# A change to a kernel

A Trainium2 kernel in raw Bass. Each change is traced through the code before it is run; then its result is given, and at the end why.

## The inputs

From the reference program:

~~~python
D_MODEL = 1024
BATCH = 1
SEQ = 512
DEPTH = 1
HEAD_DIM = 64
A_Q_HEADS = 6
A_KV_HEADS = 2
A_GROUPS = A_Q_HEADS // A_KV_HEADS
B_Q_HEADS = 6
B_KV_HEADS = 2
B_GROUPS = B_Q_HEADS // B_KV_HEADS
M_HEADS = 4
N_MEM = 256
GRID_W = 64
Q_BLOCK = 128
WINDOW = 128
ROPE_THETA = 10000.0
N_BRANCHES = 3
N_EXPERTS = 32
TOP_K = 4
D_EXPERT = D_MODEL
SWIGLU_ALPHA = 1.702
SWIGLU_LIMIT = 7.0
MOE_BLOCK = 128
EPS = 1e-6
A_Q = A_Q_HEADS * HEAD_DIM
A_KV = A_KV_HEADS * HEAD_DIM
B_Q = B_Q_HEADS * HEAD_DIM
B_KV = B_KV_HEADS * HEAD_DIM
M_Q = M_HEADS * HEAD_DIM
GATE_W = N_BRANCHES * D_MODEL
IN_WIDTH = A_Q + 2 * A_KV + B_Q + 2 * B_KV + M_Q + GATE_W
kernel_name = "hybrid_gated_gqa_window_memory_moe_encoder"
_drawn_inputs = setup_inputs
def setup_inputs(seed: int = 0) -> dict:
    key = jax.random.key(seed)
    ks = jax.random.split(key, 24)
    f32 = jnp.float32
    w = lambda k, shape, fan_in: jax.random.normal(k, shape, f32) * fan_in ** -0.5
    gain = lambda k, shape: 1.0 + 0.02 * jax.random.normal(k, shape, f32)
    small = lambda k, shape, sc: sc * jax.random.normal(k, shape, f32)
    L = DEPTH
    return {
        "x": jax.random.normal(ks[0], (BATCH, SEQ, D_MODEL), f32),
        "mem": jax.random.normal(ks[1], (BATCH, N_MEM, D_MODEL), f32),
        "norm_mix": gain(ks[2], (L, D_MODEL)),
        "w_in": w(ks[3], (L, D_MODEL, IN_WIDTH), D_MODEL),
        "q_norm_a": gain(ks[4], (L, HEAD_DIM)),
        "k_norm_a": gain(ks[5], (L, HEAD_DIM)),
        "sink_b": small(ks[6], (L, B_Q_HEADS), 0.5),
        "norm_mem": gain(ks[7], (L, D_MODEL)),
        "w_mem_kv": w(ks[8], (L, D_MODEL, 2 * M_Q), D_MODEL),
        "w_branch_a": w(ks[9], (L, A_Q, D_MODEL), A_Q),
        "w_branch_b": w(ks[10], (L, B_Q, D_MODEL), B_Q),
        "w_branch_m": w(ks[11], (L, M_Q, D_MODEL), M_Q),
        "w_out": w(ks[12], (L, D_MODEL, D_MODEL), D_MODEL),
        "norm_ffn": gain(ks[13], (L, D_MODEL)),
        "w_router": w(ks[14], (L, D_MODEL, N_EXPERTS), D_MODEL),
        "b_router": small(ks[15], (L, N_EXPERTS), 0.01),
        "w_gate_up": w(ks[16], (L, N_EXPERTS, D_MODEL, 2 * D_EXPERT), D_MODEL),
        "b_gate_up": small(ks[17], (L, N_EXPERTS, 2 * D_EXPERT), 0.02),
        "w_down": w(ks[18], (L, N_EXPERTS, D_EXPERT, D_MODEL), D_EXPERT),
        "b_down": small(ks[19], (L, N_EXPERTS, D_MODEL), 0.02),
        "norm_final": gain(ks[20], (D_MODEL,)),
    }
def setup_inputs(seed=0):
    import zlib
    import numpy as np
    out = dict(_drawn_inputs(seed))
    spreads = {}
    factors = {'norm_mix': 3.018,
     'q_norm_a': 6.422,
     'k_norm_a': 7.023,
     'sink_b': 61.576,
     'norm_mem': 5.471,
     'b_gate_up': 18.361,
     'b_down': 21.312,
     'norm_final': 8.678,
     'norm_ffn': 4.428,
     'b_router': 6.634}
    for name, (base, spread) in spreads.items():
        noise = np.random.default_rng([zlib.crc32(name.encode()), seed]).standard_normal(out[name].shape)
        drawn = base * np.exp(spread * noise) if base else spread * noise
        out[name] = __import__('jax').numpy.asarray(drawn.astype(out[name].dtype))
    for name, factor in factors.items():
        out[name] = (out[name] * factor).astype(out[name].dtype)
    return out
~~~

## The kernel

This version passes the check below. Parts that the changes do not touch are left out, as marked.

~~~python
from contextlib import ExitStack
import numpy as np
import concourse.bass as bass
from concourse import mybir
ALU = mybir.AluOpType
ACT = mybir.ActivationFunctionType
AX_X = mybir.AxisListType.X
F32 = mybir.dt.float32
F32R = mybir.dt.float32r
BF16 = mybir.dt.bfloat16
I32 = mybir.dt.int32
U32 = mybir.dt.uint32
P = 128
D = 1024
SEQ = 512
TB = SEQ // P
KD = D // P
N_MEM = 256
# ... lines 19 to 25 left out
SCALE = HD ** -0.5
MASKED = -1e30
N_EXP = 32
TOP_K = 4
ALPHA = 1.702
LIMIT = 7.0
SLOTS = 96
# ... lines 33 to 36 left out
CHOICES = TB * TOP_K
# ... lines 38 to 41 left out
COLS = 512
UNIT = KD * COLS
W_ROPE = 4 * TB * HD
def constants():
# ... lines 46 to 63 left out
    before = (p[:, None] < p[None, :]).astype(np.float32)
    counter = np.broadcast_to(p[None, :].astype(np.float32), (P, P))
# ... lines 66 to 69 left out
class Tally:
    def __init__(self, eng, sem, start=0):
        self.eng, self.sem, self.n = eng, sem, start
# ... lines 73 to 75 left out
    def link(self, ins):
        self.inc(ins)
        self.eng.wait_ge(self.sem, self.n)
def encoder_kernel(nc, x, mem, norm_mix, w_in, q_norm_a, k_norm_a, sink_b, norm_mem, w_mem_kv,
# ... lines 80 to 82 left out
    with ctx:
        KIB = 1024
        base = -(-nc.sbuf_base // 32) * 32
        ctx.enter_context(nc.sbuf_tensor("whole_sbuf", [P, (nc.sbuf_usable_end - base - 64) // 4], F32))
        def sb(name, shape, dt, at):
            return nc.alloc_sbuf_tensor_at(name, shape, dt, offset=base + at)
        def sem(name):
            return ctx.enter_context(nc.semaphore(name))
# ... lines 91 to 126 left out
        def small(name, shape, dt):
            nonlocal at
            t = sb(name, shape, dt, at)
            size = int(np.prod(shape[1:])) * (2 if dt == BF16 else 4)
            at += -(-size // 32) * 32
            return t
# ... lines 133 to 144 left out
        head_max = small("head_max", [P, 2, TB], F32)
        neg_max = small("neg_max", [P, 2, TB], F32)
        row_sum = small("row_sum", [P, 2, TB], F32)
# ... lines 148 to 154 stand in the diff
        cols = sb("cols", [P, 8], F32, 206 * KIB + 1024)
        ident_b = sb("ident_b", [P, P], BF16, 206 * KIB + 1056)
        ones = sb("ones", [P, P], F32, 206 * KIB + 1312)
        at = 112 * KIB
        x2_t = small("x2_t", [P, KD, P], F32)
        router_w = small("router_w", [P, KD, N_EXP], F32)
        router_g = small("router_g", [P, KD, N_EXP], F32)
        router_b = small("router_b", [P, N_EXP], F32)
        before = small("before", [P, P], F32)
        logits = small("logits", [P, TB, N_EXP], F32)
# ... lines 165 to 168 left out
        top_e = small("top_e", [P, TB, TOP_K], F32)
        top_sum = small("top_sum", [P, TB], F32)
        top_inv = small("top_inv", [P, TB], F32)
        one_hot = small("one_hot", [P, TB, N_EXP, TOP_K], F32)
        place_hot = sb("place_hot", [P, TB, N_EXP, TOP_K], F32, 112 * KIB)
        chosen = small("chosen", [P, TB, N_EXP], F32)
        chosen_sum = small("chosen_sum", [P, TB + 1, N_EXP], F32)
        count_gt = small("count_gt", [P, MOST_BLOCKS, N_EXP], F32)
        blocks = small("blocks", [P, N_EXP], F32)
        blocks_end = small("blocks_end", [P, 3, N_EXP], F32)
        blocks_start = small("blocks_start", [P, 3, N_EXP], F32)
# ... lines 180 to 182 left out
        place = small("place", [P, TB, N_EXP], F32)
# ... lines 184 to 187 left out
        dest_vals = small("dest_vals", [P, CHOICES, 2], F32)
        rank_0 = small("rank_0", [P, TB], F32)
        slot_hot_0 = small("slot_hot_0", [P, TB, SLOTS], F32)
        assert at <= 128 * KIB
# ... lines 192 to 197 stand in the diff
        h_w = [sb(f"h_w{i}", [P, 2 * D], F32R, at * KIB) for i, at in enumerate((0, 8, 16, 24, 128, 136, 112, 120))]
        xt_hi = sb("xt_hi", [P, KD, SLOTS], F32R, 160 * KIB)
        xt_lo = sb("xt_lo", [P, KD, SLOTS], F32R, 163 * KIB)
        xg = [sb(f"xg{i}", [SLOTS, D], F32, (166 + 4 * i) * KIB) for i in range(2)]
        at_hi = sb("at_hi", [P, KD, SLOTS], F32R, 174 * KIB)
        at_lo = sb("at_lo", [P, KD, SLOTS], F32R, 177 * KIB)
        sg_sb = sb("sg_sb", [SLOTS, D], F32, 180 * KIB)
        act_sb = sb("act_sb", [SLOTS, D], F32, 184 * KIB)
        y_sb = sb("y_sb", [SLOTS, D], F32, 188 * KIB)
# ... lines 207 to 209 left out
        mark_act = small("mark_act", [1, 1], F32)
        mark_pool = small("mark_pool", [1, 1], F32)
        y_gate = small("y_gate", [SLOTS, 2], F32)
# ... lines 213 to 215 left out
        slot_gates = small("slot_gates", [SLOTS, NJ], F32)
        no_rows = small("no_rows", [SLOTS, 1], I32)
        gather_row = small("gather_row", [SLOTS, 2], I32)
# ... lines 219 to 225 stand in the diff
        xf = sb("xf", [P, TB, D], F32, 96 * KIB)
# ... lines 227 to 232 stand in the diff
        x_in = [sem(f"x_in{t}") for t in range(TB)]
        mem_in = sem("mem_in")
        const_in = sem("const_in")
# ... lines 236 to 316 left out
        slots_ready = sem("slots_ready")
        xg_in = [sem(f"xg_in{i}") for i in range(2)]
        x_ps = sem("x_ps")
# ... lines 320 to 326 stand in the diff
        gs_ready = sem("gs_ready")
        act_ready = sem("act_ready")
        at_ps = sem("at_ps")
# ... lines 330 to 332 left out
        gate_kept = sem("gate_kept")
        added = sem("added")
        marked = sem("marked")
        rows_kept = sem("rows_kept")
        xf_in = [sem(f"xf_in{t}") for t in range(TB)]
        fgain_in = sem("fgain_in")
        fsq_done = sem("fsq_done")
# ... lines 340 to 366 left out
        BANK = [0 if u == 3 else 4 * (u % 2) for u in range(18)]
# ... lines 368 to 399 left out
        WIDTH = {"m": N_MEM, "a": SEQ, "b": 3 * P}
        PAIRS = (GROUPS, M_HEADS // 2, GROUPS)
# ... lines 402 to 427 left out
        def _(sp):
# ... lines 429 to 443 left out
            for h in range(8):
                gain = q_norm_a if h < N_Q else k_norm_a
                sp.dma_start(head_gain[:, h, :], gain.to_broadcast([P, HD])).then_inc(rope_in, 16)
            sp.dma_start(sinks[:], sink_b.to_broadcast([P, N_Q])).then_inc(rope_in, 16)
# ... lines 448 to 453 left out
            sp.dma_start(ffn_gain[:], norm_ffn.to_broadcast([P, D])).then_inc(router_in, 16)
            sp.wait_ge(gemm_ps, GEMMS[16])
            sp.dma_start(router_w[:], w_router[0].rearrange("(k p) e -> p k e", p=P)).then_inc(router_in, 16)
            sp.dma_start(router_b[:], b_router.to_broadcast([P, N_EXP])).then_inc(router_in, 16)
# ... lines 458 to 473 left out
            sp.dma_start(h2_rows[SEQ:SEQ + SLOTS, :], x[0, 0:SLOTS, :]).then_inc(rows_out, 16)
# ... lines 475 to 486 left out
            with sp.Fori(0, pairs_but_one) as i:
                for b in range(2):
                    e_gu = sp.value_load(job_table[0:1, 0, bass.ds(i * 2 + b + 1, 1)], min_val=0, max_val=N_EXP - 1)
                    e_dn = sp.value_load(job_table[0:1, 0, bass.ds(i * 2 + b, 1)], min_val=0, max_val=N_EXP - 1)
# ... lines 491 to 496 left out
            e_last = [sp.value_load(job_table[0:1, 0, bass.ds(pairs_but_one * 2 + b, 1)], min_val=0, max_val=N_EXP - 1) for b in range(2)]
            for p in range(PARTS + DN_PARTS):
# ... lines 499 to 501 left out
                    load_gu(e_last[1], m, p)
                else:
# ... lines 504 to 510 stand in the diff
                sp.wait_ge(out_ready, t + 1)
                sp.dma_start(out[0, t * P:(t + 1) * P, :], xf[:, t, :]).then_inc(out_done, 16)
            sp.wait_ge(out_done, 16 * TB)
        @block.scalar
        def _(act):
# ... lines 516 to 518 left out
            act.dma_start(counter[:], fixed[:, P:2 * P]).then_inc(const_in, 16)
            act.dma_start(cols[:], fixed[:, 2 * P:2 * P + 8]).then_inc(const_in, 16)
            for n in range(2):
                for k in range(n * KD // 2, (n + 1) * KD // 2):
                    act.wait_ge(tr_ps, k + 1)
                    nc.scalar.activation(h_hi[:, k, :], ps[:, k, :], ACT.Identity, scale=gains[:, k:k + 1]).then_inc(h_hi_done, 1)
                split_high(act, 0, (n,))
            for t in range(TB):
                act.wait_ge(x_in[t], 16)
                nc.scalar.activation(x_squares[:, t, :], x_sb[:, t, :], ACT.Square, accum_out=row_ss[:, t:t + 1]).then_inc(sq_done, 1)
            split_high(act, 1)
            act.wait_ge(mem_in, 16 * MB)
            for t in range(MB):
                nc.scalar.activation(mem_squares[:, t, :], mem_sb[:, t, :], ACT.Square,
                                     accum_out=row_ss[:, 4 + t:5 + t]).then_inc(sq_done, 1)
            act.wait_ge(ms_ready, 1)
            nc.scalar.activation(row_rt[:, 0:6], row_ms[:, 0:6], ACT.Sqrt).then_inc(rt_ready, 1)
            act.wait_ge(rstd_ready, 1)
            def take_mem():
                for q in range(KD // 2):
                    act.wait_ge(tr_ps, KD + q + 1)
                    for k in (2 * q, 2 * q + 1):
                        ins = nc.scalar.activation(mem_hi[:, k, :], ps[:, 4 + q, (k % 2) * N_MEM:(k % 2 + 1) * N_MEM], ACT.Identity,
                                                   scale=gains[:, KD + k:KD + k + 1])
# ... lines 543 to 558 left out
            nc.scalar.activation(head_rt[:], head_ss[:], ACT.Sqrt).then_inc(rt_ready, 1)
# ... lines 560 to 563 left out
            def prepare(b):
                for j in range(PAIRS[b]):
                    act.wait_ge(qk_ps, PREP_BANKS[b] + j + 1)
                    nc.scalar.activation(q_t[0:HD, j, :], ps[0:HD, 4 + j, :], ACT.Copy).then_inc(qk_low, 1)
                act.wait_ge(qk_ps, PREP_BANKS[b + 1])
                nc.scalar.activation(k_t[:], ps[:, 4 + PAIRS[b], :], ACT.Copy).then_inc(qk_low, 1)
            def exps(n):
                kind = HEADS[n][0]
                w = WIDTH[kind]
                for half in range(2):
                    act.wait_ge(max_ready, 2 * n + half + 1)
                    for qb in range(2 * half, 2 * half + 2):
                        if n:
                            act.wait_ge(pt_ps, TB * (n - 1) + qb + 1)
                        nc.scalar.activation(probs[:, qb, 0:w], ps[:, qb, 0:w], ACT.Exp, bias=neg_max[:, n % 2, qb:qb + 1],
                                             scale=SCALE, accum_out=row_sum[:, n % 2, qb:qb + 1]).then_inc(exp_done, 1)
# ... lines 580 to 593 left out
            def take_y(n):
                half, chunk = HEADS[n][2:]
                act.wait_ge(y_ps, n + 1)
                nc.scalar.activation(y_t[HD * half:HD * (half + 1), chunk, :], ps[HD * half:HD * (half + 1), 6 + n % 2, :],
                                     ACT.Copy).then_inc(y_done, 1)
# ... lines 599 to 618 left out
            nc.scalar.activation(y_hi[:], y_t[:], ACT.Copy).then_inc(y_hi_done, 1)
            def take_merged(ks):
                for k in ks:
                    act.wait_ge(mt_ps, k + 1)
                    nc.scalar.activation(h_hi[:, k, :], ps[:, k, :], ACT.Copy).then_inc(m_hi_done, 1)
            for i in range(6):
                g = 4 + 2 * i
                for t in range(TB):
# ... lines 627 to 629 left out
                    nc.scalar.activation(gate_sb[:, t, :], ps[:, t, :], ACT.Sigmoid, scale=row_rstd[:, t:t + 1]).then_inc(gate_done, 1)
# ... lines 631 to 635 left out
            def square(t):
# ... lines 637 to 639 left out
                nc.scalar.activation(ps[:, 2:4, :], x2[:, t, :].rearrange("p (a n) -> p a n", a=2), ACT.Square,
                                     accum_out=row_ss[:, t:t + 1]).then_inc(sq2_done, 1)
            def root(t):
                act.wait_ge(ms2_ready, t + 1)
                nc.scalar.activation(row_rt[:, t:t + 1], row_ms[:, t:t + 1], ACT.Sqrt).then_inc(rt2_ready, 1)
            def take_x2(t):
# ... lines 646 to 648 left out
                nc.scalar.activation(x2_t[:, 4:8, :], ps[:, 1, :].rearrange("p (k m) -> p k m", k=4),
                                     ACT.Copy).then_inc(x2t_a, 1)
            def moe_high(i, m):
# ... lines 652 to 654 left out
                nc.scalar.activation(h_w[m % H_SLOTS][:], a_w[m % A_SLOTS][:], ACT.Copy).then_inc(wh_done, 1)
# ... lines 656 to 664 left out
            for t in range(TB):
                act.wait_ge(top_ready, t + 1)
                nc.scalar.activation(top_e[:, t, :], top_v[:, t, 0:TOP_K], ACT.Exp, bias=top_neg[:, t:t + 1],
                                     accum_out=top_sum[:, t:t + 1]).then_inc(top_exp, 1)
            def of_two_banks(n):
# ... lines 670 to 677 stand in the diff
            def take_act(j):
                act.wait_ge(at_ps, j + 1)
                nc.scalar.activation(at_hi[:].rearrange("p (h k) m -> p h (k m)", h=2), of_two_banks(6), ACT.Copy).then_inc(at_hi_done, 1)
            def sigmoid(j, between=None):
                nc.scalar.activation(sg_sb[:].rearrange("p (h n) -> p h n", h=2), ps[0:SLOTS, 0:2, :], ACT.Relu, bias=limits[0:SLOTS, 0:1],
                                     scale=-1.0).then_inc(under_limit, 1)
# ... lines 684 to 686 left out
                nc.scalar.activation(sg_sb[:], sg_sb[:], ACT.Sigmoid, bias=limits[0:SLOTS, 1:2], scale=-ALPHA).then_inc(sg_ready, 1)
            def keep_gate(j, b):
                nc.scalar.activation(y_gate[:, b:b + 1], slot_gates[:, bass.ds(j, 1)], ACT.Copy).then_inc(gate_kept, 1)
            def take_y(j, b):
                act.wait_ge(gate_kept, j + 1)
                act.wait_ge(added, j * 16 + 16)
                nc.scalar.activation(y_sb[:].rearrange("p (h n) -> p h n", h=2), ps[0:SLOTS, 4:6, :], ACT.Copy,
                                     scale=y_gate[:, b:b + 1]).then_inc(y_ready, 1)
            for m in (3, 4, 5):
                moe_high(0, m)
            act.wait_ge(limits_ready, 1)
            nc.scalar.activation(mark_act[:], ones[0:1, 0:1], ACT.Copy).then_inc(y_ready, 1)
# ... lines 699 to 706 stand in the diff
                    name_gu(1)
                if p == KD - 1:
                    wait_part(act, 0, KD - 1)
# ... lines 710 to 713 left out
            with act.Fori(0, pairs_but_one) as i:
                for b in range(2):
                    j = i * 2 + b
                    for p in range(PARTS):
# ... lines 718 to 720 left out
                            wait_part(act, i, stream(b, p))
                            sigmoid(j + 1)
                        if p == KD + 1:
# ... lines 724 to 730 stand in the diff
                    take_y(j, b)
            for p in range(KD):
                if p == 2:
                    take_act(pairs_but_one * 2)
                if p == KD - 1:
                    wait_part(act, pairs_but_one, stream(0, p))
# ... lines 737 to 757 stand in the diff
            pool.dma_start(band[:, 0:2, :], fixed[:, 3 * P + 8:5 * P + 8].rearrange("p (a n) -> p a n", a=2)).then_inc(band_in, 16)
            pool.dma_start(ident_b[:], fixed[:, 0:P]).then_inc(band_in, 16)
# ... lines 760 to 766 stand in the diff
                    pool.dma_start(bias_f[N_EXP * g:N_EXP * (g + 1), :], bias).then_inc(bias_in, 16)
                pool.wait_ge(bias_in, 48 * (n + 1))
                def to_parts(rows):
                    step.link(nc.gpsimd.tensor_copy(part[rows, :], bias_f[rows, :]))
                def take_off(rows):
                    step.link(nc.gpsimd.tensor_tensor(bias_f[rows, :], bias_f[rows, :], part[rows, :], ALU.subtract))
# ... lines 773 to 779 left out
            def mark(n):
                pool.wait_ge(marked, n)
                nc.gpsimd.tensor_tensor(mark_sb[:], ones[0:1, 0:1], ones[0:1, 0:1], ALU.mult).then_inc(marked, 1)
            def keep_row(row, j):
                nc.gpsimd.tensor_tensor(row, slot_rows[:, bass.ds(j, 1)], no_rows[:], ALU.add).then_inc(rows_kept, 1)
            def gather(s, rows):
                nc.gpsimd.indirect_dma_start(out=xg[s][:], out_offset=None, in_=h2_rows,
                                             in_offset=bass.IndirectOffsetOnAxis(ap=rows, axis=0)).then_inc(xg_in[s], 16)
            def add_rows(s):
                nc.gpsimd.indirect_dma_start(out=x_rows, out_offset=bass.IndirectOffsetOnAxis(ap=sum_row[:, s:s + 1], axis=0),
                                             in_=y_sb[:], in_offset=None, compute_op=ALU.add).then_inc(added, 16)
            pool.dma_start(x_rows[SEQ:SEQ + SLOTS, :], x[0, 0:SLOTS, :]).then_inc(added, 16)
# ... lines 792 to 798 left out
            for g in range(3):
                nc.gpsimd.memset(expert_gu[N_EXP * g:N_EXP * g + 1, :], 1.0).then_inc(first_expert, 1)
# ... lines 801 to 808 left out
            nc.gpsimd.tensor_tensor(job_vals[:, :, 1, :], job_hots[:], spread(dest_vals[:, :, 1], NJ), ALU.mult).then_inc(vals_ready, 1)
# ... lines 810 to 813 left out
            keep_row(gather_row[:, 0:1], 2)
            pool.wait_ge(rows_kept, 1)
            gather(0, gather_row[:, 0:1])
            pairs_but_one = pool.value_load(job_table[0:1, 1, 1:2], min_val=MIN_PAIRS - 1, max_val=NJ // 2 - 1)
            def scatter(j, b):
                pool.wait_ge(y_ready, j + 2)
                pool.wait_ge(added, j * 16 + 16)
                mark(j * 3 + 4)
                add_rows(b)
            with pool.Fori(0, pairs_but_one) as i:
                for b in range(2):
                    j = i * 2 + b
                    pool.wait_ge(x_ps, j + 2)
                    mark(j * 3 + 2)
                    keep_row(gather_row[:, 1 - b:2 - b], j + 3)
                    keep_row(sum_row[:, b:b + 1], j)
                    pool.wait_ge(rows_kept, j * 2 + 3)
# ... lines 831 to 844 stand in the diff
            step = Tally(dve, dve_chain)
            dve.wait_ge(tr_ps_gain, 1)
            nc.vector.tensor_copy(gains[:], ps[:, 0, 0:3 * KD]).then_inc(gains_ready, 1)
            dve.wait_ge(gains_ready, 1)
            for n in range(2):
                for k in range(n * KD // 2, (n + 1) * KD // 2):
                    dve.wait_ge(h_hi_done, k + 1)
                    nc.vector.scalar_tensor_tensor(out=h_lo[:, k, :], in0=ps[:, k, :], scalar=gains[:, k:k + 1],
                                                   in1=h_hi[:, k, :].bitcast(F32), op0=ALU.mult, op1=ALU.subtract).then_inc(h_lo_done, 1)
# ... lines 854 to 856 left out
            nc.vector.tensor_scalar(row_ms[:, 0:6], row_ss[:, 0:6], 1.0 / D, EPS, ALU.mult, ALU.add).then_inc(ms_ready, 1)
            dve.wait_ge(rt_ready, 1)
            nc.vector.reciprocal(row_rstd[:, 0:6], row_rt[:, 0:6]).then_inc(rstd_ready, 1)
            for q in range(KD // 2):
                dve.wait_ge(h_hi_done, KD + q + 1)
                for k in (2 * q, 2 * q + 1):
                    ins = nc.vector.scalar_tensor_tensor(out=mem_lo[:, k, :], in0=ps[:, 4 + q, (k % 2) * N_MEM:(k % 2 + 1) * N_MEM],
                                                         scalar=gains[:, KD + k:KD + k + 1], in1=mem_hi[:, k, :].bitcast(F32),
                                                         op0=ALU.mult, op1=ALU.subtract)
# ... lines 866 to 871 left out
            nc.vector.tensor_scalar(head_ss[:], head_ss[:], 1.0 / HD, EPS, ALU.mult, ALU.add).then_inc(ms_ready, 1)
# ... lines 873 to 900 left out
            nc.vector.tensor_scalar(sinks8[:], sinks[:].rearrange("p (h a) -> p h a", a=1).to_broadcast([P, N_Q, TB]), 1.0 / SCALE, None,
                                    ALU.mult).then_inc(rope_done, 1)
# ... lines 903 to 1005 left out
            def choose(t):
# ... lines 1007 to 1011 left out
                ins = nc.vector.tensor_tensor(chosen_sum[:, t + 1, :], chosen_sum[:, t, :], chosen[:, t, :], ALU.add)
# ... lines 1013 to 1039 left out
            nc.vector.tensor_tensor(slot_hot_0[:], counter[:, 1:SLOTS + 1].rearrange("p (a s) -> p a s", a=1).to_broadcast([P, TB, SLOTS]),
                                    rank_0[:].rearrange("p (t a) -> p t a", a=1).to_broadcast([P, TB, SLOTS]), ALU.is_equal).then_inc(hot_0_ready, 1)
# ... lines 1042 to 1045 left out
            nc.vector.scalar_tensor_tensor(out=gather_row[:, 0:1], in0=row_miss_0[:], scalar=-1.0, in1=ps[0:SLOTS, 2, 0:1],
                                           op0=ALU.add, op1=ALU.add).then_inc(row_0_ready, 1)
# ... lines 1048 to 1052 left out
            for g in range(3):
                nc.vector.tensor_tensor(blocks_start[:, g, :], blocks_end[:, g, :], blocks[:], ALU.subtract).then_inc(blocks_ready, 1)
# ... lines 1055 to 1061 left out
            nc.vector.tensor_tensor(job_hot[:], job_ge[:], job_lt[:], ALU.mult).then_inc(hot_ready, 1)
            for t in range(TB):
                step.inc(nc.vector.tensor_tensor(place_hot[:, t, :, :], one_hot[:, t, :, :],
                                                 place[:, t, :].rearrange("p (e k) -> p e k", k=1).to_broadcast([P, N_EXP, TOP_K]), ALU.mult))
            dve.wait_ge(hot_ps, 1)
            step.link(nc.vector.tensor_copy(job_table[0:1, 0, 0:NJ], ps[0:1, 3, 0:NJ]))
            nc.vector.memset(table_end[:], 0.0).then_inc(table_ready, 1)
            for t in range(TB):
                step.inc(nc.vector.tensor_reduce(dest[:, t * TOP_K:(t + 1) * TOP_K], place_hot[:, t, :, :].rearrange("p e k -> p k e"), AX_X, ALU.add))
            dve.wait_ge(hot_ready, 1)
            nc.vector.tensor_copy(job_hot_b[:], job_hot[:]).then_inc(hot_b_ready, 1)
            dve.wait_ge(dve_chain, step.n)
            step.link(nc.vector.tensor_scalar(dest_job[:], dest[:], 1.0 / SLOTS, 0.5 / SLOTS - 0.5, ALU.mult, ALU.add))
            step.link(nc.vector.tensor_copy(dest_jobf[:], dest_job[:]))
            step.inc(nc.vector.scalar_tensor_tensor(out=dest_slot[:], in0=dest_jobf[:], scalar=-float(SLOTS), in1=dest[:],
                                                    op0=ALU.mult, op1=ALU.add))
            dve.wait_ge(top_exp, TB)
            step.link(nc.vector.reciprocal(top_inv[:], top_sum[:]))
            step.inc(nc.vector.tensor_tensor(dest_vals[:, :, 1].rearrange("p (t k) -> p t k", t=TB), top_e[:],
                                             top_inv[:].rearrange("p (t a) -> p t a", a=1).to_broadcast([P, TB, TOP_K]), ALU.mult))
            def number_hots():
                dve.wait_ge(dve_chain, step.n)
                dve.wait_ge(rows_out, 16 * (1 + 2 * TB))
                nc.vector.tensor_tensor(job_hots[:], counter[:, 0:NJ].rearrange("p (a j) -> p a j", a=1).to_broadcast([P, CHOICES, NJ]),
# ... lines 1086 to 1091 stand in the diff
                step.link(nc.vector.tensor_scalar(row_miss[:], ps[0:SLOTS, 5, 0:NJ], 0.0, cols[0:SLOTS, 4:5], ALU.is_equal, ALU.mult))
                nc.vector.scalar_tensor_tensor(out=slot_rows[:], in0=row_miss[:], scalar=-1.0, in1=ps[0:SLOTS, 5, 0:NJ],
                                               op0=ALU.add, op1=ALU.add).then_inc(slots_ready, 1)
            def low_xt(j):
                dve.wait_ge(xt_hi_done, j + 1)
                nc.vector.tensor_tensor(xt_lo[:].rearrange("p (h k) m -> p h (k m)", h=2), ps[:, 6:8, 0:4 * SLOTS],
                                        xt_hi[:].bitcast(F32).rearrange("p (h k) m -> p h (k m)", h=2), ALU.subtract).then_inc(xt_lo_done, 1)
            def low_act(j):
                dve.wait_ge(at_hi_done, j + 1)
                nc.vector.tensor_tensor(at_lo[:].rearrange("p (h k) m -> p h (k m)", h=2), ps[:, 6:8, 0:4 * SLOTS],
                                        at_hi[:].bitcast(F32).rearrange("p (h k) m -> p h (k m)", h=2), ALU.subtract).then_inc(at_lo_done, 1)
            def clamp(j):
                nc.vector.tensor_scalar(act_sb[:].rearrange("p (h n) -> p h n", h=2), ps[0:SLOTS, 2:4, :], LIMIT, -LIMIT,
                                        ALU.min, ALU.max).then_inc(l_ready, 1)
            def activate(j):
                dve.wait_ge(sg_ready, j + 1)
                sg = sg_sb[:].rearrange("p (h n) -> p h n", h=2)
                nc.vector.scalar_tensor_tensor(out=sg, in0=ps[0:SLOTS, 0:2, :], scalar=LIMIT, in1=sg,
                                               op0=ALU.min, op1=ALU.mult).then_inc(gs_ready, 1)
                dve.wait_ge(l_ready, j + 1)
                dve.wait_ge(gs_ready, j + 1)
                nc.vector.scalar_tensor_tensor(out=act_sb[:], in0=act_sb[:], scalar=1.0, in1=sg_sb[:],
                                               op0=ALU.add, op1=ALU.mult).then_inc(act_ready, 1)
# ... lines 1115 to 1126 left out
            nc.vector.tensor_scalar(y_sb[:].rearrange("p (h n) -> p h n", h=2), ps[0:SLOTS, 0:2, :], LIMIT, None, ALU.min).then_inc(gs_ready, 1)
# ... lines 1128 to 1130 left out
            dve.wait_ge(gs_ready, 1)
            step.link(nc.vector.tensor_tensor(sg_sb[:], sg_sb[:], y_sb[:], ALU.mult))
            dve.wait_ge(l_ready, 1)
            nc.vector.scalar_tensor_tensor(out=act_sb[:], in0=act_sb[:], scalar=1.0, in1=sg_sb[:],
                                           op0=ALU.add, op1=ALU.mult).then_inc(act_ready, 1)
# ... lines 1136 to 1152 left out
            for p in range(KD + 1):
# ... lines 1154 to 1156 left out
                    wait_part(dve, pairs_but_one, stream(0, p))
                    clamp(pairs_but_one * 2 + 1)
                if p == KD:
# ... lines 1160 to 1173 stand in the diff
                nc.tensor.matmul(bank, hi, w_hi, start=start, stop=False)
                nc.tensor.matmul(bank, hi, w_lo, start=False, stop=False)
                return nc.tensor.matmul(bank, lo, w_hi, start=False, stop=stop)
            def gemm(u, hi, lo, free, ks=None, ready=None, between=None):
# ... lines 1178 to 1180 left out
                h_w, l_w = kview(wh[u % 2], n_k, COLS), kview(wl[u % 2], n_k, COLS)
                for t in range(UNIT_TB[u]):
                    free(t)
                    for k in ks:
# ... lines 1185 to 1191 left out
                        last = three(ps[:, BANK[u] + t, :], hi[:, k, m], lo[:, k, m], h_w[:, k, :], l_w[:, k, :], k == 0, k == n_k - 1)
                    if ks[-1] == n_k - 1:
                        last.then_inc(gemm_ps, 1)
            def turn(bank, col, src):
                n = src.shape[0]
                return nc.tensor.transpose(ps[0:src.shape[1], bank, col:col + n], src, ident[0:n, 0:n])
            pe.wait_ge(ident_in, 16)
            pe.wait_ge(gains_in, 48)
            turn(0, 0, gain_rows[:]).then_inc(tr_ps_gain, 1)
# ... lines 1201 to 1206 left out
            for t in range(TB):
                pe.wait_ge(x_in[t], 16)
                for k in range(KD):
                    last = turn(k, t * P, x_sb[:, t, k * P:(k + 1) * P])
                    if t == TB - 1:
                        last.then_inc(tr_ps, 1)
# ... lines 1213 to 1216 left out
            for k in range(KD):
                for t in range(MB):
                    last = turn(4 + k // 2, (k % 2) * N_MEM + t * P, mem_sb[:, t, k * P:(k + 1) * P])
                if k % 2:
                    last.then_inc(tr_ps, 1)
            gemm(1, h_hi, h_lo, lambda t: pe.wait_ge(h_lo_done, KD + t + 1))
            gemm(2, h_hi, h_lo, lambda t: pe.wait_ge(proj_done, t + 1))
            def prepare(n):
# ... lines 1225 to 1233 left out
                for j in range(PAIRS[b]):
                    for t in range(TB):
                        last = turn(4 + j, t * P, proj[:, t, q0 + j * P:q0 + (j + 1) * P])
                    last.then_inc(qk_ps, 1)
                for c in range(4):
                    src = kv_mem[:, c % 2, (c // 2) * P:(c // 2 + 1) * P] if k0 is None else proj[:, c, k0:k0 + P]
                    last = turn(4 + PAIRS[b], c * P, src)
                last.then_inc(qk_ps, 1)
            def scores(n, qb):
# ... lines 1243 to 1254 left out
                if kind == "b":
# ... lines 1256 to 1260 left out
                    last = nc.tensor.matmul(ps[:, qb, 2 * P:3 * P], ident_b[:], band[:, 1 if qb < TB - 1 else 2, :],
                                            start=False, stop=True, skip_group_check=True)
                else:
                    keys = k_t[:, (chunk - 6) * N_MEM:(chunk - 5) * N_MEM] if kind == "m" else k_t[:]
                    last = nc.tensor.matmul(ps[:, qb, 0:WIDTH[kind]], q_b, keys, start=True, stop=True)
                last.then_inc(score_ps, 1)
            def turn_probs(n, qb):
# ... lines 1268 to 1272 left out
                for c in range(hi - lo):
                    last = turn(4 + qb % 2, c * P, probs[:, qb, (off + c) * P:(off + c + 1) * P])
                last.then_inc(pt_ps, 1)
            def times_v(n):
# ... lines 1277 to 1284 left out
                for qb in range(TB):
                    pe.wait_ge(pt_done, TB * n + qb + 1)
                    lo, hi = window(qb)[:2] if kind == "b" else (0, len(v))
                    for c in range(lo, hi):
                        last = nc.tensor.matmul(ps[:, 6 + n % 2, qb * P:(qb + 1) * P], v[c], probs_t[:, c, qb * P:(qb + 1) * P],
# ... lines 1290 to 1305 left out
            def turn_merged(ks, free):
                if ks[0]:
                    pe.wait_ge(merge_done, 4 * TB)
                for k in ks:
                    free(k)
                    for t in range(TB):
                        last = turn(k, t * P, merged[:, t, k * P:(k + 1) * P])
# ... lines 1313 to 1334 left out
            def turn_x2(t):
# ... lines 1336 to 1339 left out
                for k in range(KD):
                    last = turn(k // 4, (k % 4) * P, x2[:, t, k * P:(k + 1) * P])
                last.then_inc(x2t_ps, 1)
            def route(t):
# ... lines 1344 to 1346 left out
                for k in range(KD):
                    last = nc.tensor.matmul(ps[:, 4 + t, 0:N_EXP], x2_t[:, k, :], router_g[:, k, :], start=k == 0, stop=k == KD - 1)
                last.then_inc(lg_ps, 1)
# ... lines 1350 to 1368 left out
            for t in range(TB):
                last = nc.tensor.matmul(ps[0:SLOTS, 2, 0:TOP_K], slot_hot_0[:, t, :], dest_vals[:, t * TOP_K:(t + 1) * TOP_K, 0],
                                        start=t == 0, stop=t == TB - 1)
            last.then_inc(row_0_ps, 1)
            stay_awake(4)
            pe.wait_ge(blocks_ready, 3)
            turn(1, 0, blocks_end[:].rearrange("p g e -> p (g e)"))
            turn(1, P, blocks_start[:].rearrange("p g e -> p (g e)")).then_inc(blocks_ps, 1)
            stay_awake(3)
            pe.wait_ge(hot_ready, 1)
            nc.tensor.matmul(ps[0:1, 3, 0:NJ], cols[0:N_EXP, 6:7], job_hot[0:N_EXP, :], start=True, stop=True).then_inc(hot_ps, 1)
            stay_awake(4)
            def slot_tables(k):
                if k == 4:
                    pe.wait_ge(vals_ready, 1)
                    for c in range(CHOICES):
# ... lines 1385 to 1390 stand in the diff
                last.then_inc(x_ps, 1)
            def turn_act(j):
                pe.wait_ge(act_ready, j + 1)
                for k in range(KD):
                    last = turn(6 + k // 4, (k % 4) * SLOTS, act_sb[:, k * P:(k + 1) * P])
                last.then_inc(at_ps, 1)
            def gate_up(i, j, m0, between):
                pe.wait_ge(expert_gu_ready, j + 1)
                for n in range(4):
                    nc.tensor.matmul(ps[0:SLOTS, n, :], expert_gu[:], bias_gu[:, n * COLS:(n + 1) * COLS], start=True, stop=False)
                pe.wait_ge(xt_lo_done, j + 1)
                for k in range(KD):
# ... lines 1403 to 1405 left out
                    for x_part in (xt_hi, xt_lo):
                        for n in range(4):
                            nc.tensor.matmul(ps[0:SLOTS, n, :], x_part[:, k, :], w_h[:, n * COLS:(n + 1) * COLS], start=False, stop=False)
                    wait_low(pe, i, m)
                    for n in range(4):
                        last = nc.tensor.matmul(ps[0:SLOTS, n, :], xt_hi[:, k, :], w_l[:, n * COLS:(n + 1) * COLS], start=False, stop=k == KD - 1)
# ... lines 1412 to 1421 stand in the diff
                    w_h, w_l = h_w[m % H_SLOTS], l_w[m % A_SLOTS]
                    wait_high(pe, i, m)
                    for k in range(2):
# ... lines 1425 to 1431 stand in the diff
                            last = nc.tensor.matmul(ps[0:SLOTS, 4 + n, :], at_hi[:, 2 * q + k, :], w_l[:, (2 * k + n) * COLS:(2 * k + n + 1) * COLS],
                                                    start=False, stop=q == DN_PARTS - 1 and k == 1)
                    last.then_inc(gemm_ps, 1)
# ... lines 1435 to 1442 left out
            with pe.Fori(0, pairs_but_one) as i:
                for b in range(2):
# ... lines 1445 to 1452 left out
                    pe.wait_ge(gs_ready, j + 1)
                    pe.wait_ge(l_ready, j + 1)
# ... lines 1455 to 1462 left out
                    turn_act(j + 1)
            pe.wait_ge(gs_ready, j + 1)
            pe.wait_ge(l_ready, j + 1)
# ... lines 1466 to 1471 stand in the diff
    import concourse.bacc as bacc
    from concourse.bass_utils import run_bass_kernel_spmd
# ... lines 1474 to 1480 left out
    out = nc.dram_tensor("out_x", (1, SEQ, D), F32, kind="ExternalOutput").ap()
# ... lines 1482 to 1484 left out
~~~

## The check

Each version is built for the chip and then run in the instruction-level simulator with its race detector on. The run must end, and the outputs must be finite and agree with the reference within bounds. A version can fail by a data race, a semaphore race, a deadlock, NaN or inf, wrong values, a read of memory that it has not written, or a refusal by the build. The simulator fills memory that was never written with NaN and refuses most reads of bytes that still belong to an earlier tile. The race detector takes semaphore waits and drains, with what follows from them, as order. Queue order serves between TensorE's matmuls and transposes, except in the row-tile case below; on another engine it does not order a compute instruction's write after an earlier compute instruction's read, whatever the distance. It also counts as data races, when nothing orders them, two engines on one PSUM bank and 32-partition quadrant, reads included; two matmuls from different row tiles of one tiling mode into one bank and quadrant; and two Pool instructions in which different Q7 cores both read or both write the same 16 partitions, the cores being counted from each operand's start partition. A wait on an engine's compute instruction covers its earlier compute instructions. Most reads of SBUF or PSUM bytes last written under another tensor's name are refused, padding included.

## Change 1, to the kernel above

~~~diff
--- before.py
+++ after.py
@@ -148,7 +148,7 @@
         sink_exp = small("sink_exp", [P, 2, TB], F32)
         row_inv = small("row_inv", [P, 2, TB], F32)
         assert at <= 200 * KIB
-        bias_down = sb("bias_down", [96, D], BF16, 200 * KIB)
+        gate_t = sb("gate_t", [N_EXP, SEQ], F32, 200 * KIB)
         bias_gu = sb("bias_gu", [96, 2 * D], BF16, 202 * KIB)
         ident = sb("ident", [P, P], F32, 206 * KIB)
         counter = sb("counter", [P, P], F32, 206 * KIB + 512)
@@ -192,6 +192,7 @@
         slot_hot = sb("slot_hot", [P, CHOICES, SLOTS], F32, 174 * KIB)
         job_vals = sb("job_vals", [P, CHOICES, 2, NJ], F32, 180 * KIB)
         job_hots = sb("job_hots", [P, CHOICES, NJ], F32, 187 * KIB)
+        gate_e = sb("gate_e", [P, TB, N_EXP], F32, 190 * KIB + 512)
         A_AT = (96, 104, 64, 72, 80, 88, 32, 40, 48, 56, 144, 152)
         a_w = [sb(f"a_w{i}", [P, 2 * D], F32, at * KIB) for i, at in enumerate(A_AT)]
         l_w = [sb(f"l_w{i}", [P, 2 * D], F32R, at * KIB) for i, at in enumerate(A_AT)]
@@ -219,7 +220,6 @@
         sum_row = small("sum_row", [SLOTS, 2], I32)
         job_hot_b = small("job_hot_b", [96, NJ], BF16)
         expert_gu = small("expert_gu", [96, SLOTS], BF16)
-        expert_dn = small("expert_dn", [96, SLOTS], BF16)
         row_miss = small("row_miss", [SLOTS, NJ], F32)
         row_miss_0 = small("row_miss_0", [SLOTS, 1], F32)
         assert at <= 196 * KIB
@@ -227,6 +227,13 @@
         final_gain = sb("final_gain", [P, D], F32, 202 * KIB)
         final_stat = sb("final_stat", [P, 4, TB], F32, 206 * KIB + 1824)
         f_ss, f_ms, f_rt, f_rstd = (final_stat[:, n, :] for n in range(4))
+        down_bias = sb("down_bias", [N_EXP, D], F32, 160 * KIB)
+        y_hi_last = sb("y_hi_last", [SLOTS, D], F32R, 170 * KIB)
+        y_lo_last = sb("y_lo_last", [SLOTS, D], F32R, 180 * KIB)
+        token_hot = sb("token_hot", [SLOTS, TB, P], F32R, 184 * KIB)
+        row_f = sb("row_f", [SLOTS, 1], F32, 186 * KIB)
+        xf_squares = sb("xf_squares", [P, D], F32, 0)
+        LAST_BANK = (0, 2, 6, 4)
         ps = ctx.enter_context(nc.psum_tensor("ps", [P, 8, 512], F32))
         h2_rows = nc.dram_tensor("h2_rows", (SEQ + SLOTS, D), F32).ap()
         x_rows = nc.dram_tensor("x_rows", (SEQ + SLOTS, D), F32).ap()
@@ -320,7 +327,16 @@
         xt_hi_done = sem("xt_hi_done")
         xt_lo_done = sem("xt_lo_done")
         expert_gu_ready = sem("expert_gu_ready")
-        expert_dn_ready = sem("expert_dn_ready")
+        gate_e_ready = sem("gate_e_ready")
+        gate_t_ps = sem("gate_t_ps")
+        gate_t_ready = sem("gate_t_ready")
+        down_bias_in = sem("down_bias_in")
+        y_hi_ready = sem("y_hi_ready")
+        y_lo_ready = sem("y_lo_ready")
+        row_f_ready = sem("row_f_ready")
+        token_hot_ready = sem("token_hot_ready")
+        last_ps = sem("last_ps")
+        xf_ready = sem("xf_ready")
         under_limit = sem("under_limit")
         sg_ready = sem("sg_ready")
         l_ready = sem("l_ready")
@@ -504,7 +520,8 @@
                     load_dn(e_last[(p - KD) // DN_PARTS], m, (p - KD) % DN_PARTS)
             wait_part(sp, pairs_but_one, stream(0, KD - 1))
             sp.dma_start(final_gain[:], norm_final.rearrange("(a n) -> a n", a=1).to_broadcast([P, D])).then_inc(fgain_in, 16)
-            sp.wait_ge(added, pairs_but_one * 32 + 48)
+            sp.dma_start(down_bias[:], b_down[0]).then_inc(down_bias_in, 16)
+            sp.wait_ge(added, pairs_but_one * 32 + 32)
             for t in range(TB):
                 sp.dma_start(xf[:, t, :], x_rows[t * P:(t + 1) * P, :]).then_inc(xf_in[t], 16)
             for t in range(TB):
@@ -670,8 +687,6 @@
                 return ps[:, n:n + 2, 0:4 * SLOTS]
             def name_gu(j):
                 nc.scalar.activation(expert_gu[:], job_hot_b[:, bass.ds(j, 1)].to_broadcast([96, SLOTS]), ACT.Copy).then_inc(expert_gu_ready, 1)
-            def name_dn(j):
-                nc.scalar.activation(expert_dn[:], job_hot_b[:, bass.ds(j, 1)].to_broadcast([96, SLOTS]), ACT.Copy).then_inc(expert_dn_ready, 1)
             def take_xt(j):
                 act.wait_ge(x_ps, j + 1)
                 nc.scalar.activation(xt_hi[:].rearrange("p (h k) m -> p h (k m)", h=2), of_two_banks(6), ACT.Copy).then_inc(xt_hi_done, 1)
@@ -699,8 +714,11 @@
             take_xt(0)
             act.wait_ge(table_ready, 1)
             act.wait_ge(vals_ready, 1)
+            act.wait_ge(gate_e_ready, 1)
             for m in (6, 7):
                 moe_high(0, m)
+            act.wait_ge(gate_t_ps, 1)
+            nc.scalar.activation(gate_t[:], ps[0:N_EXP, 4, :], ACT.Copy).then_inc(gate_t_ready, 1)
             for p in range(KD):
                 if p == 1:
                     act.wait_ge(hot_b_ready, 1)
@@ -724,7 +742,6 @@
                             take_xt(j + 2)
                         moe_high(i, stream(b, p) + H_LEAD)
                         if p == 0:
-                            name_dn(j)
                             keep_gate(j, b)
                         if p == 1:
                             name_gu(j + 2)
@@ -737,21 +754,27 @@
                     sigmoid(pairs_but_one * 2 + 1)
                 moe_high(pairs_but_one, stream(0, p) + H_LEAD)
                 if p == 0:
-                    name_dn(pairs_but_one * 2)
                     keep_gate(pairs_but_one * 2, 0)
             wait_part(act, pairs_but_one, stream(0, PARTS - 1))
-            name_dn(pairs_but_one * 2 + 1)
             take_act(pairs_but_one * 2 + 1)
             take_y(pairs_but_one * 2, 0)
             keep_gate(pairs_but_one * 2 + 1, 1)
+            nc.scalar.activation(mark_act[:], ones[0:1, 0:1], ACT.Sqrt).then_inc(gate_kept, 1)
+            act.wait_ge(gate_kept, pairs_but_one * 2 + 3)
             wait_part(act, pairs_but_one, stream(0, PARTS + DN_PARTS - 1))
-            take_y(pairs_but_one * 2 + 1, 1)
-            for t in range(TB):
-                act.wait_ge(xf_in[t], 16)
-                nc.scalar.activation(ps[:, 2 * t:2 * t + 2, :], xf[:, t, :].rearrange("p (a n) -> p a n", a=2), ACT.Square,
-                                     accum_out=f_ss[:, t:t + 1]).then_inc(fsq_done, 1)
+            nc.scalar.activation(y_hi_last[:].rearrange("p (h n) -> p h n", h=2), ps[0:SLOTS, 4:6, :], ACT.Copy,
+                                 scale=y_gate[:, 1:2]).then_inc(y_hi_ready, 1)
+            def root_of_sum(t):
                 act.wait_ge(fms_ready, t + 1)
                 nc.scalar.activation(f_rt[:, t:t + 1], f_ms[:, t:t + 1], ACT.Sqrt).then_inc(frt_ready, 1)
+            for t in range(TB):
+                act.wait_ge(xf_ready, t + 1)
+                if t:
+                    act.wait_ge(fsq_done, t)
+                nc.scalar.activation(xf_squares[:], xf[:, t, :], ACT.Square, accum_out=f_ss[:, t:t + 1]).then_inc(fsq_done, 1)
+                if t:
+                    root_of_sum(t - 1)
+            root_of_sum(TB - 1)
         @block.gpsimd
         def _(pool):
             step = Tally(pool, pool_chain)
@@ -760,7 +783,7 @@
             nc.gpsimd.memset(ones[:], 1.0)
             nc.gpsimd.memset(band[:, 2, :], MASKED).then_inc(ones_ready, 1)
             nc.gpsimd.memset(q_t[:], 0.0).then_inc(q_zero, 1)
-            bias_pieces = [(bias_gu[:, 0:D], b_gate_up[0][:, 0:D]), (bias_gu[:, D:2 * D], b_gate_up[0][:, D:2 * D]), (bias_down[:], b_down[0])]
+            bias_pieces = [(bias_gu[:, 0:D], b_gate_up[0][:, 0:D]), (bias_gu[:, D:2 * D], b_gate_up[0][:, D:2 * D])]
             pool.wait_ge(y_ps, NH)
             for n, (part, bias) in enumerate(bias_pieces):
                 for g in range(3):
@@ -831,14 +854,14 @@
                     mark(j * 3 + 3)
                     gather(1 - b, gather_row[:, 1 - b:2 - b])
                     scatter(j, b)
-            for b in range(2):
-                j = pairs_but_one * 2 + b
-                mark(j * 3 + 2)
-                keep_row(sum_row[:, b:b + 1], j)
-                pool.wait_ge(rows_kept, pairs_but_one * 4 + 2 + b)
-                mark(j * 3 + 3)
-                scatter(j, b)
-            pool.wait_ge(added, pairs_but_one * 32 + 48)
+            j = pairs_but_one * 2
+            mark(j * 3 + 2)
+            keep_row(sum_row[:, 0:1], j)
+            pool.wait_ge(rows_kept, pairs_but_one * 4 + 2)
+            mark(j * 3 + 3)
+            scatter(j, 0)
+            keep_row(sum_row[:, 1:2], j + 1)
+            pool.wait_ge(added, pairs_but_one * 32 + 32)
             pool.wait_ge(xg_in[0], pairs_but_one * 16 + 32)
         @block.vector
         def _(dve):
@@ -1086,6 +1109,9 @@
                                         dest_jobf[:].rearrange("p (c a) -> p c a", a=1).to_broadcast([P, CHOICES, NJ]), ALU.is_equal).then_inc(hots_ready, 1)
                 nc.vector.tensor_tensor(slot_hot[:], counter[:, 0:SLOTS].rearrange("p (a j) -> p a j", a=1).to_broadcast([P, CHOICES, SLOTS]),
                                         dest_slot[:].rearrange("p (c a) -> p c a", a=1).to_broadcast([P, CHOICES, SLOTS]), ALU.is_equal).then_inc(hots_ready, 1)
+                step.link(nc.vector.tensor_tensor(place_hot[:], one_hot[:], dest_vals[:, :, 1].rearrange("p (t e k) -> p t e k", t=TB, e=1)
+                                                  .to_broadcast([P, TB, N_EXP, TOP_K]), ALU.mult))
+                nc.vector.tensor_reduce(gate_e[:], place_hot[:], AX_X, ALU.add).then_inc(gate_e_ready, 1)
             def take_slots():
                 dve.wait_ge(slots_ps, 1)
                 step.inc(nc.vector.tensor_copy(slot_gates[:], ps[0:SLOTS, 5, NJ:2 * NJ]))
@@ -1160,14 +1186,38 @@
                     activate(pairs_but_one * 2 + 1)
                 moe_low(pairs_but_one, stream(0, p) + LOW_LEAD)
             low_act(pairs_but_one * 2 + 1)
+            dve.wait_ge(at_ps, pairs_but_one * 2 + 2)
+            dve.wait_ge(rows_kept, pairs_but_one * 4 + 3)
+            nc.vector.tensor_copy(row_f[:], sum_row[:, 1:2]).then_inc(row_f_ready, 1)
+            dve.wait_ge(row_f_ready, 1)
+            for t in range(TB):
+                nc.vector.tensor_scalar(token_hot[:, t, :], counter[0:SLOTS, :], float(t * P), row_f[:, 0:1], ALU.add,
+                                        ALU.is_equal).then_inc(token_hot_ready, 1)
+            dve.wait_ge(y_hi_ready, 1)
+            nc.vector.scalar_tensor_tensor(out=y_lo_last[:].rearrange("p (h n) -> p h n", h=2), in0=ps[0:SLOTS, 4:6, :], scalar=y_gate[:, 1:2],
+                                           in1=y_hi_last[:].bitcast(F32).rearrange("p (h n) -> p h n", h=2), op0=ALU.mult,
+                                           op1=ALU.subtract).then_inc(y_lo_ready, 1)
             dve.wait_ge(fgain_in, 16)
-            for t in range(TB):
+            def add_last(t):
+                dve.wait_ge(xf_in[t], 16)
+                dve.wait_ge(last_ps, t + 1)
+                v = xf[:, t, :].rearrange("p (h n) -> p h n", h=2)
+                nc.vector.tensor_tensor(v, v, ps[:, LAST_BANK[t]:LAST_BANK[t] + 2, :], ALU.add).then_inc(xf_ready, 1)
+            def mean(t):
                 dve.wait_ge(fsq_done, t + 1)
                 nc.vector.tensor_scalar(f_ms[:, t:t + 1], f_ss[:, t:t + 1], 1.0 / D, EPS, ALU.mult, ALU.add).then_inc(fms_ready, 1)
+            def norm(t):
                 dve.wait_ge(frt_ready, t + 1)
                 step.link(nc.vector.reciprocal(f_rstd[:, t:t + 1], f_rt[:, t:t + 1]))
                 nc.vector.scalar_tensor_tensor(out=xf[:, t, :], in0=xf[:, t, :], scalar=f_rstd[:, t:t + 1], in1=final_gain[:],
                                                op0=ALU.mult, op1=ALU.mult).then_inc(out_ready, 1)
+            add_last(0)
+            add_last(1)
+            for t in range(TB):
+                mean(t)
+                if t + 2 < TB:
+                    add_last(t + 2)
+                norm(t)
         @block.tensor
         def _(pe):
             def three(bank, hi, lo, w_hi, w_lo, start, stop):
@@ -1385,6 +1435,10 @@
                         last = nc.tensor.matmul(ps[0:SLOTS, 5, 0:2 * NJ], slot_hot[:, c, :], job_vals[:, c, :, :].rearrange("p v j -> p (v j)"),
                                                 start=c == 0, stop=c == CHOICES - 1)
                     last.then_inc(slots_ps, 1)
+                    pe.wait_ge(gate_e_ready, 1)
+                    for t in range(TB):
+                        last = turn(4, t * P, gate_e[:, t, :])
+                    last.then_inc(gate_t_ps, 1)
             def turn_tokens(s):
                 for k in range(KD):
                     last = turn(6 + k // 4, (k % 4) * SLOTS, xg[s][:, k * P:(k + 1) * P])
@@ -1412,10 +1466,7 @@
                     last.then_inc(gemm_ps, 1)
                     between(k)
             def down(i, j, m0, between):
-                pe.wait_ge(expert_dn_ready, j + 1)
                 pe.wait_ge(y_ready, j + 1)
-                for n in range(2):
-                    nc.tensor.matmul(ps[0:SLOTS, 4 + n, :], expert_dn[:], bias_down[:, n * COLS:(n + 1) * COLS], start=True, stop=False)
                 pe.wait_ge(at_lo_done, j + 1)
                 for q in range(DN_PARTS):
                     m = m0 + q
@@ -1425,7 +1476,7 @@
                         for a_part in (at_hi, at_lo):
                             for n in range(2):
                                 nc.tensor.matmul(ps[0:SLOTS, 4 + n, :], a_part[:, 2 * q + k, :], w_h[:, (2 * k + n) * COLS:(2 * k + n + 1) * COLS],
-                                                 start=False, stop=False)
+                                                 start=q == 0 and k == 0 and a_part is at_hi, stop=False)
                     wait_low(pe, i, m)
                     for k in range(2):
                         for n in range(2):
@@ -1466,6 +1517,27 @@
             gate_up(pairs_but_one, j + 1, stream(0, 0), last_act_but_one)
             down(pairs_but_one, j, stream(0, KD), last_act_of_all)
             down(pairs_but_one, j + 1, stream(0, PARTS), lambda q: None)
+            def down_biases(t):
+                for n in range(2):
+                    nc.tensor.matmul(ps[:, LAST_BANK[t] + n, :], gate_t[:, t * P:(t + 1) * P], down_bias[:, n * COLS:(n + 1) * COLS],
+                                     start=True, stop=False)
+            def last_rows(t):
+                for y_part in (y_hi_last, y_lo_last):
+                    for n in range(2):
+                        last = nc.tensor.matmul(ps[:, LAST_BANK[t] + n, :], token_hot[:, t, :], y_part[:, n * COLS:(n + 1) * COLS],
+                                                start=False, stop=y_part is y_lo_last)
+                last.then_inc(last_ps, 1)
+            pe.wait_ge(gate_t_ready, 1)
+            pe.wait_ge(down_bias_in, 16)
+            pe.wait_ge(gs_ready, pairs_but_one * 2 + 2)
+            pe.wait_ge(l_ready, pairs_but_one * 2 + 2)
+            down_biases(0)
+            pe.wait_ge(token_hot_ready, TB)
+            pe.wait_ge(y_lo_ready, 1)
+            for t in range(TB):
+                last_rows(t)
+                if t + 1 < TB:
+                    down_biases(t + 1)
 _INS = ["x", "mem", "norm_mix", "w_in", "q_norm_a", "k_norm_a", "sink_b", "norm_mem", "w_mem_kv", "w_branch_a", "w_branch_b",
         "w_branch_m", "w_out", "norm_ffn", "w_router", "b_router", "w_gate_up", "b_gate_up", "w_down", "b_down", "norm_final"]
 def kernel(**inputs):
~~~

### Trace

1. The diff in order.
   - `bias_down` (200 KiB) becomes `gate_t` [32,512] F32. `gate_e` is new at 190.5 KiB, and `expert_dn` leaves the small area.
   - New aliases: `down_bias` 160, `y_hi_last` 170, `y_lo_last` 180, `token_hot` 184, `row_f` 186, `xf_squares` 0 (KiB), plus `LAST_BANK`.
   - One semaphore goes and ten come.
   - SP loads `down_bias` and waits for `added` 16 lower.
   - ACT drops `name_dn`, copies `gate_t`, writes `y_hi_last`, and squares into SBUF.
   - Pool prepares two bias pieces, does not scatter the last job, and keeps `sum_row[:, 1:2]`.
   - DVE builds `gate_e`, `token_hot` and `y_lo_last`, adds to `xf`, and reorders the norm.
   - PE turns `gate_e` into bank 4, starts `down` at its first matmul, and adds bias and last rows in the banks of `LAST_BANK`.

2. Arithmetic. The old result was gate·(down + bias) per slot. Now `gate_e[p,t,e]` sums one_hot·gate over k, and `gate_t`ᵀ·`down_bias` gives Σ gate·b_down for every token, covering all jobs. The last job is added as `token_hot`ᵀ·y. `counter + t*P == row_f` is 1 exactly for the token of the slot. `row_miss` moves empty slots to another row; the column constant is left out, but `gather` uses the same rows into `h2_rows` of SEQ + SLOTS rows, so empties lie past SEQ. A job has one expert, so no token repeats. The values agree.

3. `gate_e` on DVE. `number_hots` first waits `dve_chain`, which covers the earlier `place_hot` reduces and `dest_vals`. The product is followed by `step.link`, then the reduce increments `gate_e_ready`. The broadcast operand has three free dims (t 4, e step 0, k 4). The Trainium skill gives the tensor-tensor layout three 3-D patterns, with partitions carried apart, so it fits. Does `h_w[6]` at 112 KiB overwrite `place_hot`? ACT now waits `gate_e_ready` ahead of `moe_high(0, 6)`, which closes it.

4. Bytes of `gate_e`: 190.5 to 191 KiB. `job_hots` starts at 187 KiB with 64·NJ bytes, and `job_vals` in 7 KiB bounds NJ at 56, so it ends by 190.5. `y_sb` (188–192) overlaps later. Its first write reads banks 0 and 1 of job 0's finished gate_up, and `slot_tables` tests k == 4, so it appears to be the between callback of that gate_up; PE's turns then come before. The call itself is left out. The older tenant of these bytes is not printed either.

5. Could ACT stop at `gate_t_ps`? PE needs parts 0..4, `vals_ready` and `gate_e_ready`. ACT has issued high parts up to 7 by then, and `gate_e_ready` comes from the same `number_hots` that already feeds `vals_ready`, for which ACT waited at this spot. No cycle shows.

6. Bank 4. The transposes fill ps[0:32, 4, 0:512], and ACT copies all of it. Could `down` of job 0 overwrite it first? Its first matmul now comes after `at_lo_done` ≥ 1, which follows ACT's `take_act(0)`, later than the copy on ACT; a wait on that instruction covers the earlier one. For later jobs, `y_ready` ≥ j+1 names `take_y(j-1)`. Start is set once for each n, on at_hi with q = k = 0, so each bank is cleared exactly once.

7. Pool counts, p = `pairs_but_one`. `rows_kept` is 1+4p after the loop, 4p+2 for job 2p, 4p+3 for the last row; DVE waits 4p+3. Is `sum_row[:, 1:2]` still read by the scatter of 2p-1? `scatter(2p, 0)` waited `added` 32p+16, which that scatter completes. The new `keep_row` lacks a `mark` before it, but it writes column 1 while the in-flight DMA reads column 0, and both operands start at partition 0. `added` then ends at 32p+32, as SP and Pool wait.

8. SP now loads `xf` (96–112 KiB) while job 2p+1 may still run `down`. Do its weights lie there? ACT prepares m = 3..7 in front, and `stream(0, p) + H_LEAD` continues for eight p; with the first job's parts 0..7 this makes stream(0,0) = 8. Then last gate_up is 8..15, down of 2p is 16..19, and of 2p+1 is 20..23. With 12 addresses, 20..23 give 48, 56, 144, 152. The slots at 96 and 104 are parts 12 and 13, used by gate_up, finished before `down` of 2p whose scatter SP awaited. The definition of `stream` is left out; the numbers agree with a pair of 24 parts.

9. `down_bias` 160–164 covers `xt_hi` and part of `xt_lo`. SP's `wait_part(..., stream(0, KD - 1))` is the wait ACT uses before the last `sigmoid`, hence the end of gate_up; PE had waited `xt_lo_done`. The last `take_xt` is j+2 = 2p+1. Closed.

10. `y_hi_last` 170–174 is xg1. Its last gather is job 2p+1, and ACT waited `x_ps` 2p+2. The surplus gather of job 2p+2 goes to xg0, 166–170. `y_lo_last` covers `sg_sb`, and `token_hot` and `row_f` cover `act_sb`: DVE's `at_ps` ≥ 2p+2 follows `act_ready` and PE's reads of `act_sb`. All are fully written on 96 rows before PE reads.

11. Last banks. Pair 0,1 is free after `gs_ready` 2p+2 (itself after `sg_ready`), pair 2,3 after `l_ready` 2p+2. Pair 6,7 was read by ACT and DVE before `at_lo_done` 2p+2, which `down` awaited. Pair 4,5 is written at t = 3, past `y_lo_ready`, which follows `y_hi_ready`. ACT and DVE never read 4,5 together. K = 32 and K = 96 operands both start at row 0, so these are not two row tiles of one mode. Every group starts with F32 and adds F32R; each matmul's own operands match.

12. ACT's Sqrt mark raises `gate_kept` to 2p+3, and ACT waits for it, so `y_gate[:, 1:2]` is settled before use as scale; DVE reads it after `y_hi_ready`.

13. Tail. DVE: add 0, add 1, mean 0, add 2, norm 0, mean 1, add 3, norm 1, and so on. ACT: square 0, square 1, root 0, square 2, root 1, square 3, root 2, root 3. Square 1 needs `xf_ready` 2, root 0 needs mean 0, norm 0 needs root 0: no loop. `xf_squares` at 0 overlaps `h_w[0]`, but `xf_ready` follows `last_ps`, after every matmul; its rewrites wait `fsq_done`. Norm's write in place waits `frt_ready`, after ACT's read.

14. Weighing. The riskiest new access is the early `xf` load under the last `down`; parts 20..23 sit elsewhere and `added` ≥ 32p+32 closes the rest. The remaining doubt lies in the unseen older tenant of `gate_e` and the missing `mark`. No fault was found, and a pass is expected.

Verdict before the run: it passes the check (chance of passing: 82 in 100).

### Result

The version passed the check.

## Why change 1 passed

A near version failed with a data race:

~~~text
RaceCondition: Single-core race (core 0)
WRITE(sum_row_203) without proper synchronization with prior op READ(sum_row_203) that updates added to 496, but this WRITE only waited on added >= 480.
Prior Instruction I-1995 :  PL DMACopy out=[dt.float32@x_rows_set:[[1024, 608], [1, 1024]]] in=[dt.float32@y_sb_191_set:[[1024, 96], [1, 1024]], dt.int32@sum_row_203_set+1:[[2, 96], [1, 1]], R[Pool_last_index_1993]] queue=qPoolDynamic mode=Copy oob_is_err=True cce_op=AluOpType.add single_packet=False ant_dge_precooked=False  update:S[added]+=16
[cut]
~~~

From that version to this one:

~~~diff
--- before.py
+++ after.py
@@ -855,11 +855,11 @@
                     gather(1 - b, gather_row[:, 1 - b:2 - b])
                     scatter(j, b)
-            for b in range(2):
-                keep_row(sum_row[:, b:b + 1], pairs_but_one * 2 + b)
-            pool.wait_ge(rows_kept, pairs_but_one * 4 + 3)
             j = pairs_but_one * 2
             mark(j * 3 + 2)
+            keep_row(sum_row[:, 0:1], j)
+            pool.wait_ge(rows_kept, pairs_but_one * 4 + 2)
             mark(j * 3 + 3)
             scatter(j, 0)
+            keep_row(sum_row[:, 1:2], j + 1)
             pool.wait_ge(added, pairs_but_one * 32 + 32)
             pool.wait_ge(xg_in[0], pairs_but_one * 16 + 32)
~~~

The place most likely to break is the Pool tail, where job 2p+1 (p = `pairs_but_one`) reuses `sum_row[:, 1:2]`. The row-add of job 2p-1 takes its offsets from that column.

`added` starts with one 16 from the `x_rows` load, so job j's row-add brings it to 16(j+2); for job 2p-1 that is 32p+16. In this version `scatter(j, 0)` with j = 2p runs first and contains `pool.wait_ge(added, j * 16 + 16)`, the same 32p+16. Only after it comes `keep_row(sum_row[:, 1:2], j + 1)`. The row-add still in flight then reads column 0.

The near version wrote both columns directly after the loop. The last wait on `added` passed there was inside `scatter` for job 2p-1, and it reaches only 32p. The message gives these numbers: the prior read "updates added to 496" and the write "only waited on added >= 480", which fits p = 15, and its operand `sum_row_203_set+1` is column 1.

The deciding rule comes from the check and the message: on Pool, queue order does not order a compute instruction's write after an earlier DMA's read, and a semaphore wait does. The Trainium skill's page on DMA likewise gives the completion semaphore as the ordering a kernel author has.

What the early write would do on a chip is not run.

The trace in hindsight. The forecast was right. Step 7 decided it: it asked whether `sum_row[:, 1:2]` was still being read by the scatter of job 2p-1 and closed it with `added` 32p+16, the wait the near version lacked.

Step 13 is false in "after every matmul": `xf_ready` 1 needs only `last_ps` 1, while `last_rows(1)` to `last_rows(3)` come later. What holds is that every expert-weight matmul is done, so `h_w[0]` is free.

Step 14 ranked the `xf` load as riskiest; the near run failed at `sum_row`.

Steps 2, 4, 5 and 8 rested on left-out lines: the row constant, the callback and the older tenant, and `stream`. The pass settles step 14's doubts about `gate_e` and the missing `mark` for the simulator.

To carry over. When a loop's last trip is peeled and a small index buffer is rewritten, find the last DMA that reads that column and check that a wait on its full completion count is passed before the rewrite.
